# Ten-sublayer modulated transformer: two mixer kinds and gated feed-forward, 256 tokens

A Trainium2 kernel in Tile, and a series of changes to it. Each change is traced through the code, then its result is given.

The kernel keeps a 256 by 1024 residual `self.x` in SBUF as two token tiles and runs up to ten sublayers over it: `mixer1`, `mixer2` and `ffn`. Each sublayer ends by calling `finish` per token tile, which adds the gated result to `self.x` and prepares the next norm; `resume` later transposes that normalized tile into `hTh` and `hTl`, a high and low split that the matmuls read. Weights stream through the `raw`, `hi` and `lo` slots by `take`, `free` and `pump`. Matmul results go to PSUM tags `up` (2 banks), `tp` (2) and `dn` (4), and scratch comes from the tags `s4`, `s2` and `s1` with 6, 6 and 12 slots. Tile adds the semaphores from the traced accesses, while `manual_schedule` keeps the tensor engine in the order of the code.

## The inputs

The reference program's inputs, by name, type and shape:

~~~text
x: float32 [1, 256, 1024]
c: float32 [1, 1024]
w_ada: float32 [2, 1024, 9216]
b_ada: float32 [2, 9216]
g_norm: float32 [2, 3, 1024]
w_ffn_up: float32 [2, 2, 1024, 5632]
w_ffn_down: float32 [2, 2, 2816, 1024]
w_in: float32 [2, 1024, 2564]
b_fgate: float32 [2, 4]
conv_w: float32 [2, 4, 512]
conv_b: float32 [2, 512]
w_rgate: float32 [2, 8, 64, 64]
b_rgate: float32 [2, 512]
w_igate: float32 [2, 8, 64, 64]
b_igate: float32 [2, 512]
lru_lambda: float32 [2, 512]
g_qk: float32 [2, 2, 64]
g_mix_out: float32 [2, 1024]
w_out: float32 [2, 1024, 1024]
c_2: float32 [1, 1024]
t5_table_2: float32 [32, 4]
w_mod_2: float32 [2, 1024, 6144]
b_mod_2: float32 [2, 6144]
g_mix_2: float32 [2, 1024]
w_in_2: float32 [2, 1024, 2408]
pool_w_2: float32 [2, 4, 64, 64]
pool_scale_2: float32 [2, 256]
ca_rel_2: float32 [2, 4, 320]
mla_g_cq_2: float32 [2, 256]
mla_g_ckv_2: float32 [2, 128]
mla_w_uq_2: float32 [2, 256, 4, 96]
mla_w_ukv_2: float32 [2, 128, 4, 128]
g_group_2: float32 [2, 1024]
w_out_2: float32 [2, 1024, 1024]
g_ffn_2: float32 [2, 1024]
ffn_w1_2: float32 [2, 1024, 2816]
ffn_w3_2: float32 [2, 1024, 2816]
ffn_w2_2: float32 [2, 2816, 1024]
g_final_2: float32 [1024]
~~~

## The kernel

This version passes the check below. Parts that the changes do not touch are left out, as marked.

~~~python
from contextlib import ExitStack
import numpy as np
import concourse.bass as bass
import concourse.tile as tile
from concourse import mybir
F32 = mybir.dt.float32
F32R = mybir.dt.float32r
ACTF = mybir.ActivationFunctionType
ALU = mybir.AluOpType
AXX = mybir.AxisListType.X
PSUM = bass.MemoryType.PSUM
P = 128
D = 1024
S = 256
DFF = 2816
NBLK = DFF // 256
EPS = 1e-6
NEG = -1e30
TAKEN = -3e38
def _columns(parts):
    out, o = {}, 0
    for name, width in parts:
        out[name] = (o, width)
        o += width
    return out, o
CONST_COLS, N_CONST = _columns((
    ("ident", 128), ("tri_le", 128), ("gt", 256), ("sb_tri", 128), ("sb_keep", 128), ("rope_q", 256), ("rope_k", 256)))
MASK_COLS, N_MASK = _columns((("causal", 128), ("past", 128), ("chunk", 128)))
COL_COLS, N_COL = _columns((
    ("b_ada", 144), ("g_norm", 48), ("b_mod", 96), ("g_rms", 32), ("conv_w", 32), ("conv_b", 8), ("b_r", 8),
    ("b_i", 8), ("lam", 8), ("g_mix", 16), ("g_qk", 4), ("b_f", 8), ("g_cq", 4), ("g_ckv", 2), ("g_group", 16)))
UNIT = 1032
class Net:
    def __init__(self, ctx, tc, aps, out):
        self.tc, self.nc, self.a, self.out = tc, tc.nc, aps, out
        pool = tc.tile_pool
# ... lines 37 to 46 left out
    def pt(self, tag, bufs):
        return self.ps.tile([P, 512], F32, tag=tag, name=tag, bufs=bufs)
    def up(self):
        return self.pt("up", 2)
    def tp(self):
        return self.pt("tp", 2)
    def dn(self):
        return self.pt("dn", 4)
    def s4(self, dt=F32):
        return self.s.tile([P, 1024], dt, tag="s4", name="s4", bufs=6)
    def s2(self, dt=F32):
        return self.s.tile([P, 512], dt, tag="s2", name="s2", bufs=6)
    def s1(self, dt=F32):
        return self.s.tile([P, 256], dt, tag="s1", name="s1", bufs=12)
    def sm(self, n, tag):
        return self.small.tile([P, n], F32, tag=tag, name=tag, bufs=4)
    def col(self, name, i, n=1):
        o, _ = COL_COLS[name]
        return self.cols[:, o + i:o + i + n]
    def con(self, name):
        o, w = CONST_COLS[name]
        return self.cst[:, o:o + w]
    def start(self):
        nc = self.nc
        self.cols = self.const.tile([P, N_COL], F32, name="cols")
        nc.sync.dma_start(out=self.cols, in_=self.a["cols"])
        self.load_c(0)
        self.x = self.const.tile([P, 2, D], F32, name="x")
        nc.sync.dma_start(out=self.x, in_=self.a["x"].rearrange("p (t d) -> p t d", t=2))
        self.cst = self.const.tile([P, N_CONST], F32, name="cst")
        self.ident = self.con("ident")
        nc.sync.dma_start(out=self.ident, in_=self.a["cst"][:, 0:128])
        self.nones = self.const.tile([P, 128], F32, name="nones")
        nc.vector.memset(self.nones, -1.0)
        self.mhalf = self.const.tile([P, 8], F32, name="mhalf")
        nc.vector.memset(self.mhalf, -0.5)
        self.hTh = self.const.tile([P, 8, S], F32R, name="hTh")
        self.hTl = self.const.tile([P, 8, S], F32R, name="hTl")
    def load_c(self, i):
        c = self.const.tile([P, D], F32, tag="crow", name="crow")
        self.nc.sync.dma_start(out=c, in_=self.a["c"][i:i + 1, :].to_broadcast([P, D]))
        self.nc.scalar.activation(out=c, in_=c, func=ACTF.Silu)
        self.crow = c
    def late_start(self):
# ... lines 91 to 94 left out
        self.masks = self.const.tile([P, N_MASK], F32R, name="masks")
        nc.vector.tensor_copy(self.masks, m[:, 0:N_MASK])
        self.identr = self.const.tile([P, 128], F32R, name="identr")
# ... lines 98 to 112 left out
        self.sp2 = self.const.tile([P, 8], F32, name="sp2")
        nc.vector.tensor_scalar(self.sp2, t, 2.0, None, ALU.mult)
        self.spm4 = self.const.tile([P, 8], F32, name="spm4")
        nc.vector.tensor_scalar(self.spm4, t, -4.0, None, ALU.mult)
        self.brh = self.const.tile([P, 16], F32, name="brh")
        nc.vector.tensor_scalar(self.brh, self.col("b_r", 0, 16), 0.5, None, ALU.mult)
        self.gq8 = self.const.tile([P, 2], F32, name="gq8")
        nc.vector.tensor_scalar(self.gq8, self.col("g_qk", 0, 2), 0.125, None, ALU.mult)
    def raw(self):
        return self.wp.tile([P, 4 * UNIT], F32, tag="raw", name="raw", bufs=3)
    def enqueue(self, src, count, width):
        for i in range(0, count, 4):
            n = min(4, count - i)
            self.queue.append((src[:, i * width:(i + n) * width], n, width))
    def pump(self):
        nc = self.nc
        while self.queue and self.emitted < self.freed + 6:
# ... lines 130 to 135 left out
            hi = self.wp.tile([P, UNIT], F32R, tag="hi", name="hi", bufs=6)
            lo = self.wp.tile([P, UNIT], F32R, tag="lo", name="lo", bufs=6)
# ... lines 138 to 146 left out
    def take(self, n):
        if self.units is None:
            self.units = {}
        self.pump()
        out = [self.units.pop(self.taken + i) for i in range(n)]
        self.taken += n
        return out
    def free(self, n):
        self.freed += n
        self.pump()
    def mod_piece(self, src, dst):
        nc = self.nc
        raw = self.raw()
        nc.sync.dma_start(out=raw[:, 0:4096], in_=src)
        for b in range(4):
            sl = raw[:, b * 1024:(b + 1) * 1024]
            nc.vector.scalar_tensor_tensor(sl, sl, 1.0, self.crow, ALU.mult, ALU.mult, accum_out=dst[:, b:b + 1])
    def mod_cols(self, name):
        return self.small.tile([P, 8], F32, tag="modc", name=name, bufs=12)
    def plan(self, src, first, bias, gain, holder, what, plus=0.0, half=1.0):
        nc = self.nc
        def one(h):
# ... lines 169 to 171 left out
            self.mod_piece(src[first + h], t)
            b = self.col(bias[0], bias[1] + 4 * h, 4)
            nc.vector.scalar_tensor_tensor(t, t, plus, b, ALU.add, ALU.add)
            if gain is not None:
# ... lines 176 to 178 left out
        return [(lambda h=h: one(h)) for h in range(2)]
    def gate_row(self, mod):
        nc = self.nc
        row = self.s4()
        for n in range(2):
            ps = self.tp()
            for i in range(4):
                k = n * 4 + i
                nc.tensor.matmul(ps[:, i * 128:(i + 1) * 128], mod["gate"][:, k:k + 1].to_broadcast([P, 128]), self.ident,
                                 start=(i == 0), stop=(i == 3))
            nc.scalar.copy(row[:, n * 512:(n + 1) * 512], ps)
        mod["row"] = row
    def rstd(self, ms, n, tag):
        r = self.sm(n, tag)
        self.nc.gpsimd.tensor_tensor(r, ms, self.mhalf[:, :n], ALU.pow)
        return r
    def norm(self, t):
        nc = self.nc
        ss = self.sm(2, "ss")
        for n in range(2):
            junk = self.s2()
            nc.scalar.activation(out=junk, in_=self.x[:, t, n * 512:(n + 1) * 512], func=ACTF.Square, scale=1.0 / 32,
                                 accum_out=ss[:, n:n + 1])
        ms = self.sm(1, "ms")
        nc.vector.scalar_tensor_tensor(ms, ss[:, 0:1], EPS, ss[:, 1:2], ALU.add, ALU.add)
        return self.rstd(ms, 1, "rs")
    def norm_in(self, t):
        r = self.norm(t)
        xn = []
        for n in range(2):
            h = self.s2()
            self.nc.vector.tensor_scalar(h, self.x[:, t, n * 512:(n + 1) * 512], r[:, 0:1], None, ALU.mult)
            xn.append(h)
        return xn
    def norm_out(self, t, xn, mod):
        nc = self.nc
        for h in range(2):
            ps = self.tp()
            for i in range(4):
                sl = slice(i * 128, (i + 1) * 128)
                nc.tensor.transpose(ps[:, sl], xn[h][:, sl], self.ident)
            for g in range(2):
                full = self.s1()
                for i in range(2):
                    k = h * 4 + g * 2 + i
                    nc.scalar.activation(out=full[:, i * 128:(i + 1) * 128],
                                         in_=ps[:, (g * 2 + i) * 128:(g * 2 + i + 1) * 128], func=ACTF.Identity,
                                         scale=mod["scale"][:, k:k + 1], bias=mod["shift"][:, k:k + 1])
                f3 = full.rearrange("p (k n) -> p k n", k=2)
                k = h * 4 + g * 2
                hs = self.hTh[:, k:k + 2, t * 128:(t + 1) * 128]
                nc.vector.tensor_copy(hs, f3)
                nc.vector.tensor_tensor(self.hTl[:, k:k + 2, t * 128:(t + 1) * 128], f3, hs.bitcast(F32), ALU.subtract)
    def update(self, t, banks, mod):
        nc = self.nc
        for n in range(2):
            sl = slice(n * 512, n * 512 + 512)
            tmp = self.s2()
            nc.vector.tensor_tensor(tmp, banks[t, n], mod["row"][:, sl], ALU.mult)
            nc.vector.tensor_tensor(self.x[:, t, sl], self.x[:, t, sl], tmp, ALU.add)
    def finish(self, t, banks, mod, nxt):
        self.update(t, banks, mod)
        self.pending[t] = nxt(t)
    def resume(self, t):
        f = self.pending.pop(t)
        if f is not None:
            f()
    def gemm_tok(self, outs, t, unit, i, width):
        nc = self.nc
        hi, lo = unit
        for kk in range(2):
            k = 2 * i + kk
            xh = self.hTh[:, k, t * 128:(t + 1) * 128]
            xl = self.hTl[:, k, t * 128:(t + 1) * 128]
            ws = [(out, slice(kk * width + c, kk * width + c + n)) for out, c, n in outs]
            for out, sl in ws:
                nc.tensor.matmul(out, xh, hi[:, sl], start=(k == 0), stop=False)
                nc.tensor.matmul(out, xh, lo[:, sl], start=False, stop=False)
            for out, sl in ws:
                nc.tensor.matmul(out, xl, hi[:, sl], start=False, stop=(k == 7))
    def gemm_ch(self, banks, unit, i):
        nc = self.nc
        hi, lo = unit
        for c in range(4):
            out = banks[c // 2][:, (c % 2) * 256:(c % 2) * 256 + 256]
            for kk in range(2):
                k = 2 * i + kk
                sl = slice(kk * 512 + c * 128, kk * 512 + (c + 1) * 128)
                nc.tensor.matmul(out, hi[:, sl], self.hTh[:, k], start=(k == 0 and c % 2 == 0), stop=False)
                nc.tensor.matmul(out, hi[:, sl], self.hTl[:, k], start=False, stop=False)
                nc.tensor.matmul(out, lo[:, sl], self.hTh[:, k], start=False, stop=(k == 7 and c % 2 == 1))
    def down(self, banks, t, x, unit, first, last):
        nc = self.nc
        hi, lo = unit
        xh, xl = x
        for n in range(2):
            sl = slice(n * 512, n * 512 + 512)
            nc.tensor.matmul(banks[t, n], xh, hi[:, sl], start=first, stop=False)
            nc.tensor.matmul(banks[t, n], xh, lo[:, sl], start=False, stop=False)
        for n in range(2):
            nc.tensor.matmul(banks[t, n], xl, hi[:, n * 512:n * 512 + 512], start=False, stop=last)
    def ffn(self, mod, hooks, nxt):
        nc = self.nc
        banks = {(t, n): self.dn() for t in range(2) for n in range(2)}
        gu = {}
        dnp = {}
        pr = {}
        last = NBLK - 1
        def act_step(t, ps):
            sg = self.s1()
            nc.scalar.activation(out=sg, in_=ps[:, 0:256], func=ACTF.Silu)
            p = self.s1()
            nc.vector.tensor_tensor(p, sg, ps[:, 256:512], ALU.mult)
            pr[t] = p
        def tr_step(j, t):
            ps = self.tp()
            p = pr.pop(t)
            gh = self.s1(F32R)
            gl = self.s1(F32R)
            for i in range(2):
                nc.tensor.transpose(ps[:, i * 128:(i + 1) * 128], p[:, i * 128:(i + 1) * 128], self.ident)
            nc.scalar.activation(out=gh, in_=ps[:, 0:256], func=ACTF.Copy)
            nc.vector.tensor_tensor(gl, ps[:, 0:256], gh.bitcast(F32), ALU.subtract)
            gu[j, t] = (gh, gl)
        def down_step(j, t, kk):
            gh, gl = gu[j, t]
            sl = slice(kk * 128, (kk + 1) * 128)
            self.down(banks, t, (gh[:, sl], gl[:, sl]), dnp[j][kk], j == 0 and kk == 0, j == last and kk == 1)
        for j in range(NBLK):
            units = self.take(4)
            ps = [self.up(), self.up()]
            def up_step(t, i):
                self.gemm_tok([(ps[t], 0, 512)], t, units[i], i, 512)
            if j == 0:
                self.resume(0)
                for t in range(2):
                    for i in range(4):
                        up_step(t, i)
                        if t == 0 and i == 2:
                            self.resume(1)
                    act_step(t, ps[t])
                self.free(4)
                for h in hooks[j]:
                    h()
                continue
            for t in range(2):
                up_step(t, 0)
            self.free(1)
            for t in range(2):
                tr_step(j - 1, t)
            if j < last:
                for i in range(1, 4):
                    for t in range(2):
                        up_step(t, i)
                    self.free(1)
                for t in range(2):
                    act_step(t, ps[t])
                dnp[j - 1] = self.take(2)
                for kk in range(2):
                    for t in range(2):
                        down_step(j - 1, t, kk)
                    self.free(1)
                for h in hooks[j]:
                    h()
                continue
            for i in range(1, 4):
                up_step(0, i)
            act_step(0, ps[0])
            self.gate_row(mod)
            dnp[j - 1] = self.take(2)
            for t in range(2):
                down_step(j - 1, t, 0)
            self.free(1)
            down_step(j - 1, 0, 1)
            tr_step(j, 0)
            for i in range(1, 3):
                up_step(1, i)
                self.free(1)
            dnp[j] = self.take(2)
            for kk in range(2):
                down_step(j, 0, kk)
            up_step(1, 3)
            self.free(1)
            act_step(1, ps[1])
            self.finish(0, banks, mod, nxt)
            down_step(j - 1, 1, 1)
            self.free(1)
            tr_step(j, 1)
            for kk in range(2):
                down_step(j, 1, kk)
            self.free(2)
            self.finish(1, banks, mod, nxt)
    def score(self, t, qT, kT, extra):
        nk = 128 * (t + 1)
        banks = []
        for b in range(2):
            p3 = self.dn()[:, 0:2 * nk].rearrange("p (h k) -> p h k", h=2)
            for i in range(2):
                self.nc.tensor.matmul(p3[:, i], qT(b + 2 * i), kT(b + 2 * i, nk), start=(i == 0),
                                      stop=(extra is None and i == 1))
            if extra is not None:
                extra(p3, (b, b + 2))
            banks.append(p3)
        return banks
    def soft(self, t, banks, bias=None):
        nc = self.nc
        nm = self.sm(4, "nm")
        sums = self.sm(4, "sums")
        p = self.s4() if t else self.s2()
        p3 = p.rearrange("p (h k) -> p h k", h=4)
        if bias is None:
            for b in range(2):
                nc.vector.tensor_reduce(nm[:, b::2], banks[b], AXX, ALU.max, negate=True)
        else:
            mx = self.sm(4, "mx")
            for h in range(4):
                nc.vector.tensor_tensor_reduce(p3[:, h], banks[h % 2][:, h // 2], bias[:, h], 1.0, -3e38, ALU.add, ALU.max,
                                               mx[:, h:h + 1])
            nc.vector.tensor_scalar(nm, mx, -1.0, None, ALU.mult)
        for h in range(4):
            src = banks[h % 2][:, h // 2] if bias is None else p3[:, h]
            nc.scalar.activation(out=p3[:, h], in_=src, func=ACTF.Exp, bias=nm[:, h:h + 1], accum_out=sums[:, h:h + 1])
        rs = self.sm(4, "rsum")
        nc.vector.reciprocal(out=rs, in_=sums)
        return p3, rs
    def turn(self, t, p3):
        nc = self.nc
        out = []
        for kt in range(t + 1):
            ps = self.tp()
            for h in range(4):
                nc.tensor.transpose(ps[:, h * 128:(h + 1) * 128], p3[:, h, kt * 128:(kt + 1) * 128], self.ident)
            st = self.s2()
            if kt:
# ... lines 413 to 417 left out
    def pv(self, t, pT, rs, v):
        nc = self.nc
        po = self.tp()
        for h in range(4):
            for kt in range(t + 1):
                nc.tensor.matmul(po[:, h * 64:(h + 1) * 64], pT[kt][:, h * 128:(h + 1) * 128], v(kt, h),
                                 start=(h == 0 and kt == 0), stop=(h == 3 and kt == t))
        y = self.s1()
        nc.vector.tensor_tensor(y.rearrange("p (h d) -> p h d", h=4),
                                po[:, 0:256].rearrange("p (h d) -> p h d", h=4),
                                rs.rearrange("p (h o) -> p h o", o=1).to_broadcast([P, 4, 64]), ALU.mult)
        return y
    def mask(self, out, t, name, stop=True):
        o, w = MASK_COLS[name]
        m = self.masks[:, o:o + w]
        self.nc.tensor.matmul(out[:, :, t * 128:(t + 1) * 128], self.identr,
                              m.rearrange("p (o n) -> p o n", o=1).to_broadcast([P, 2, 128]), start=False, stop=stop)
# ... lines 435 to 443 left out
    def y_turn(self, t, y, kt, gname, gi):
# ... lines 445 to 448 left out
        for i in range(2):
# ... lines 450 to 452 left out
            nc.vector.scalar_tensor_tensor(self.hTl[:, kt + i, t * 128:(t + 1) * 128],
                                           ps[:, i * 128:(i + 1) * 128], g, hs.bitcast(F32), ALU.mult, ALU.subtract)
    def w_out(self, order, mod, nxt, between):
        banks = {(t, n): self.dn() for t in range(2) for n in range(2)}
        def x(k, t):
            return self.hTh[:, k, t * 128:(t + 1) * 128], self.hTl[:, k, t * 128:(t + 1) * 128]
        units = self.take(4)
        for u in range(4):
# ... lines 461 to 464 left out
            self.free(1)
        self.gate_row(mod)
        units = self.take(4)
        for t in range(2):
            for u in range(4):
                self.down(banks, t, x(order[4 + u], t), units[u], False, u == 3)
            if t:
                self.free(4)
            self.finish(t, banks, mod, nxt)
    def slices_tok(self, width, outs):
        units = self.take(4)
        return [[(lambda t=t, i=i: self.gemm_tok(outs(t), t, units[i], i, width)) for i in range(4)] for t in range(2)]
    def slices_ch(self, banks):
        units = self.take(4)
        def one(i):
            self.gemm_ch(banks, units[i], i)
            self.free(1)
        return [(lambda i=i: one(i)) for i in range(4)]
    def weave(self, slices, stages):
        for i, f in enumerate(slices):
            f()
            for g in stages.get(i, ()):
                g()
    def mixer1(self, l, mod, nxt):
        nc = self.nc
        a = self.a
        gates = self.mw.tile([P, 1792], F32, tag="gw", name="gatew")[:, 0:1024]
# ... lines 492 to 495 left out
        zf = self.sm(8, "zf")
        def fox_norm(t):
            bq, bk = v["c0", t]
            qk = self.s2()
            sq = self.s2()
            ss = self.sm(8, "ss8")
            nc.scalar.activation(out=sq[:, 0:256], in_=bq[:, 0:256], func=ACTF.Square, scale=0.125)
            nc.scalar.activation(out=sq[:, 256:512], in_=bk[:, 0:256], func=ACTF.Square, scale=0.125)
            nc.vector.tensor_reduce(ss, sq.rearrange("p (h d) -> p h d", h=8), AXX, ALU.add)
            nc.vector.tensor_scalar(ss, ss, EPS, None, ALU.add)
            r = self.rstd(ss, 8, "r8")
            r3 = r.rearrange("p (h o) -> p h o", o=1)
            q3 = qk.rearrange("p (h d) -> p h d", h=8)
            for i, b in enumerate((bq, bk)):
                nc.vector.tensor_tensor(q3[:, 4 * i:4 * i + 4], b[:, 0:256].rearrange("p (h d) -> p h d", h=4),
                                        r3[:, 4 * i:4 * i + 4].to_broadcast([P, 4, 64]), ALU.mult)
            nc.vector.tensor_tensor(zf[:, 4 * t:4 * t + 4], bk[:, 256:260], self.col("b_f", 4 * l, 4), ALU.add)
            v["qk", t] = qk
        def fox_turn(t):
            qk = v.pop(("qk", t))
            pt = self.tp()
            for c in range(4):
                nc.tensor.transpose(pt[:, c * 128:(c + 1) * 128], qk[:, c * 128:(c + 1) * 128], self.ident)
            pt3 = pt.rearrange("p (c n) -> p c n", c=4)
            nc.scalar.activation(out=qkT[:, 0:2, t * 128:(t + 1) * 128], in_=pt3[:, 0:2], func=ACTF.Copy,
                                 scale=self.gq8[:, l:l + 1])
            nc.scalar.activation(out=qkT[:, 2:4, t * 128:(t + 1) * 128], in_=pt3[:, 2:4], func=ACTF.Copy,
                                 scale=self.col("g_qk", 2 + l))
        def c0_outs(t):
            if ("c0", t) not in v:
                v["c0", t] = (self.up(), self.up()) if t == 0 else (self.dn(), self.dn())
            q, k = v["c0", t]
            return [(q[:, 0:256], 0, 256), (k[:, 0:260], 256, 260)]
        sl = self.slices_tok(516, c0_outs)
        self.resume(0)
        self.weave(sl[0], {2: [lambda: self.resume(1)], 3: [lambda: fox_norm(0)]})
        self.weave(sl[1], {2: [lambda: fox_turn(0)], 3: [lambda: fox_norm(1)]})
        self.free(4)
        lf = self.sm(8, "lf")
        nc.scalar.activation(out=lf, in_=zf, func=ACTF.Abs)
        nc.scalar.activation(out=lf, in_=lf, func=ACTF.Exp, scale=-1.0)
        nc.scalar.activation(out=lf, in_=lf, func=ACTF.Ln, bias=1.0)
        nc.vector.scalar_tensor_tensor(lf, zf, 0.0, lf, ALU.min, ALU.subtract)
        tril = self.con("tri_le").rearrange("p (o n) -> p o n", o=1).to_broadcast([P, 4, 128])
        tl = []
        for t in range(2):
            w = self.s2()
            nc.vector.tensor_tensor(
                w.rearrange("p (h n) -> p h n", h=4), tril,
                lf[:, 4 * t:4 * t + 4].rearrange("p (h o) -> p h o", o=1).to_broadcast([P, 4, 128]), ALU.mult)
            tl.append(w)
        gt = self.con("gt")
        def fox_score(t):
            def extra(out, heads):
# ... lines 550 to 558 left out
            def q(h):
                return qkT[(h % 2) * 64:(h % 2) * 64 + 64, h // 2, t * 128:(t + 1) * 128]
            def k(h, nk):
                return qkT[(h % 2) * 64:(h % 2) * 64 + 64, 2 + h // 2, 0:nk]
            v["fox", t] = self.soft(t, self.score(t, q, k, extra))
        def fox_tr(t):
            p3, rs = v["fox", t]
            v["foxT", t] = (self.turn(t, p3), rs)
        c1 = [self.up(), self.up()]
        self.weave(self.slices_ch(c1), {0: [lambda: fox_turn(1)]})
        u = self.s4()
        u3 = u.rearrange("p (c n) -> p c n", c=4)
        for c in range(4):
            xc = c1[c // 2][:, (c % 2) * 256:(c % 2) * 256 + 256]
            w = [self.col("conv_w", l * 16 + tap * 4 + c) for tap in range(4)]
            nc.scalar.activation(out=u3[:, c], in_=xc, func=ACTF.Identity, scale=w[3], bias=self.col("conv_b", l * 4 + c))
            for sft in range(1, 4):
                nc.vector.scalar_tensor_tensor(u3[:, c, sft:], xc[:, 0:S - sft], w[3 - sft], u3[:, c, sft:],
                                               ALU.mult, ALU.add)
        th = [None, None]
        def lru_gate(gi):
            d = self.s4()
            for b in range(2):
# ... lines 582 to 586 left out
                for i in range(2):
                    c = b * 2 + i
                    nc.scalar.activation(out=d[:, c * 256:(c + 1) * 256], in_=pg[:, i * 256:(i + 1) * 256],
                                         func=ACTF.Tanh, scale=0.5,
                                         bias=self.brh[:, gi * 8 + l * 4 + c:gi * 8 + l * 4 + c + 1])
            th[gi] = d
        c2 = [self.dn(), self.dn()]
        self.weave(self.slices_ch(c2), {0: [lambda: fox_score(0)], 2: [lambda: lru_gate(0), lambda: lru_gate(1)],
                                        3: [lambda: fox_tr(0), lambda: fox_score(1)]})
        thr, thi = th
# ... lines 597 to 707 left out
        def c4_outs(t):
            if t not in c4:
                c4[t] = self.up()
            return [(c4[t], 0, 512)]
        def vs(t):
            nc.vector.tensor_copy(vv[:, t], c4[t])
# ... lines 714 to 716 left out
        for t in range(2):
            h3 = hs.rearrange("p (c n) -> p c n", c=4)[:, :, t * 128:(t + 1) * 128]
            o = self.hTh[:, 0:4, t * 128:(t + 1) * 128]
            nc.scalar.activation(out=o, in_=h3, func=ACTF.Copy)
            nc.vector.tensor_tensor(self.hTl[:, 0:4, t * 128:(t + 1) * 128], h3, o.bitcast(F32), ALU.subtract)
        vs(1)
        def fox_pv(t):
            pT, rs = v["foxT", t]
            return self.pv(t, pT, rs, lambda kt, h: vv[:, kt, h * 64:(h + 1) * 64])
        ys = {}
        def first(t):
            ys["f", t] = self.y_norm(fox_pv(t))
            ys["s", t] = self.y_norm(stick_pv(t))
        def second(t):
            self.y_turn(t, ys["f", t], 6, "g_mix", l * 8 + 6)
            self.y_turn(t, ys["s", t], 4, "g_mix", l * 8 + 4)
        self.w_out((0, 1, 2, 3, 6, 7, 4, 5), mod, nxt,
                   {0: lambda: first(0), 2: lambda: first(1), 5: lambda: second(0), 7: lambda: second(1)})
    def mixer2(self, l, mod, nxt):
        nc = self.nc
        a = self.a
        mw = self.mw.tile([P, 1792], F32, tag="gw", name="mw2")
# ... lines 739 to 743 left out
        psc = self.mw.tile([P, 256], F32, tag="psc", name="psc")
        nc.sync.dma_start(out=psc, in_=a["pool_scale"][l:l + 1, :].to_broadcast([P, 256]))
        tb = self.mw.tile([P, 1536], F32, tag="bias", name="t5b")
        nc.sync.dma_start(out=tb, in_=a["t5_bias"])
        v = {}
        def bias_of(b, t):
            return (b[:, 0:512] if t == 0 else b[:, 512:1536]).rearrange("p (h k) -> p h k", h=4)
        cqT = self.s4()[:, 0:768].rearrange("p (c n) -> p c n", c=3)
        sv = self.s.tile([P, 2, 64], F32, tag="sv", name="sv")
        iwn = self.sm(16, "iwn")
        c0 = {}
        def lat(t):
            ps = c0[t]
            ss = self.sm(2, "ss2")
            junk = self.s2()
            nc.scalar.activation(out=junk[:, 0:256], in_=ps[:, 0:256], func=ACTF.Square, scale=1.0 / 16,
                                 accum_out=ss[:, 0:1])
            nc.scalar.activation(out=junk[:, 256:384], in_=ps[:, 256:384], func=ACTF.Square,
                                 accum_out=ss[:, 1:2])
            ms = self.sm(2, "ms2")
            nc.vector.tensor_scalar(ms[:, 0:1], ss[:, 0:1], EPS, None, ALU.add)
            nc.vector.tensor_scalar(ms[:, 1:2], ss[:, 1:2], 1.0 / 128, EPS, ALU.mult, ALU.add)
            r = self.rstd(ms, 2, "r2")
            cn = self.s2()
            nc.vector.tensor_scalar(cn[:, 0:256], ps[:, 0:256], r[:, 0:1], None, ALU.mult)
            nc.vector.tensor_scalar(cn[:, 256:384], ps[:, 256:384], r[:, 1:2], None, ALU.mult)
            nc.vector.tensor_copy(sv[:, t], ps[:, 384:448])
            nc.vector.tensor_scalar(iwn[:, 8 * t:8 * t + 8], ps[:, 448:456], float(np.float32(8 ** -0.5 * 64 ** -0.5)),
                                    None, ALU.mult)
            v["cn", t] = cn
        def lat_turn(t):
            cn = v.pop(("cn", t))
            pt = self.tp()
            for c in range(3):
                nc.tensor.transpose(pt[:, c * 128:(c + 1) * 128], cn[:, c * 128:(c + 1) * 128], self.ident)
            for c in range(3):
                g = self.col("g_cq", l * 2 + c) if c < 2 else self.col("g_ckv", l)
                nc.scalar.activation(out=cqT[:, c, t * 128:(t + 1) * 128], in_=pt[:, c * 128:(c + 1) * 128],
                                     func=ACTF.Copy, scale=g)
        def c0_outs(t):
            if t not in c0:
                c0[t] = self.up()
            return [(c0[t][:, 0:456], 0, 456)]
        sl = self.slices_tok(456, c0_outs)
        self.resume(0)
        self.weave(sl[0], {2: [lambda: self.resume(1)], 3: [lambda: lat(0)]})
        self.weave(sl[1], {2: [lambda: lat_turn(0)], 3: [lambda: lat(1)]})
        self.free(4)
        mqT = self.s4().rearrange("p (h n) -> p h n", h=4)
        mkT = self.s4().rearrange("p (h n) -> p h n", h=4)
        mv = self.s2().rearrange("p (t n) -> p t n", t=2)
        def mla_q():
            for b in range(2):
                pq = self.dn()
                for i in range(2):
                    for k in range(2):
                        nc.tensor.matmul(pq[:, i * 256:(i + 1) * 256], uq[:, k, b * 2 + i], cqT[:, k],
                                         start=(i == 0 and k == 0), stop=(i == 1 and k == 1))
                nc.vector.tensor_tensor(mqT[:, b * 2:b * 2 + 2], pq.rearrange("p (h n) -> p h n", h=2),
                                        self.con("rope_q").rearrange("p (o n) -> p o n", o=1).to_broadcast([P, 2, 256]),
                                        ALU.mult)
        def mla_kv():
            pk = self.dn()
            for i in range(2):
# ... lines 808 to 817 left out
        c1 = [self.up(), self.up()]
        self.weave(self.slices_ch(c1), {0: [lambda: lat_turn(1)], 2: [mla_q], 3: [mla_kv]})
        sakT = self.s2().rearrange("p (c n) -> p c n", c=2)
        for i in range(2):
# ... lines 822 to 824 left out
        saqT = self.s2().rearrange("p (c n) -> p c n", c=2)
        nc.scalar.activation(out=saqT, in_=c1[1].rearrange("p (c n) -> p c n", c=2), func=ACTF.Copy, scale=0.125)
        k1 = self.s1()
        k2 = self.s1()
        nc.vector.tensor_tensor(k1[0:64], c1[0][0:64, 256:512], self.con("rope_k")[0:64], ALU.mult)
        nc.vector.tensor_tensor(k2[0:64], c1[0][64:128, 256:512], self.con("rope_k")[64:128], ALU.mult)
# ... lines 831 to 833 left out
        def mla_score(t):
            v["mla", t] = self.soft(t, self.score(t, lambda h: mqT[:, h, t * 128:(t + 1) * 128],
                                                  lambda h, n: mkT[:, h, 0:n],
                                                  lambda out, heads: self.mask(out, t, "chunk")))
        def turn(name, t):
            p3, rs = v.pop((name, t))
            v[name + "T", t] = (self.turn(t, p3), rs)
        def apply(name, t, val):
            pT, rs = v.pop((name + "T", t))
            v[name + "y", t] = self.y_norm(self.pv(t, pT, rs, val))
        def mla_v(kt, h):
            return mv[:, kt, h * 64:(h + 1) * 64]
        c2 = [self.up(), self.up()]
        self.weave(self.slices_ch(c2), {0: [lambda: mla_score(0)], 1: [lambda: mla_score(1)], 2: [lambda: turn("mla", 0)],
                                        3: [lambda: turn("mla", 1)]})
        iqT = self.s4().rearrange("p (c n) -> p c n", c=4)
        nc.scalar.copy(iqT[:, 0:2], c2[0].rearrange("p (c n) -> p c n", c=2))
        nc.vector.tensor_copy(iqT[:, 2:4], c2[1].rearrange("p (c n) -> p c n", c=2))
        def select(t):
            nk = 128 * (t + 1)
            nh = 512 // nk
            sc = self.s1()
            done = 0
            for b in range(8 // nh):
                ps = self.dn()
                p3 = ps.rearrange("p (h k) -> p h k", h=nh)
                par, first = b % 2, b // 2 * nh
                pr = slice(par * 64, par * 64 + 64)
                for i in range(nh):
                    nc.tensor.matmul(p3[:, i], iqT[pr, first + i, t * 128:(t + 1) * 128], sakT[pr, 1, 0:nk],
                                     start=(i == 0), stop=(i == nh - 1))
                rl = self.s2()
                nc.scalar.activation(out=rl, in_=ps, func=ACTF.Relu)
                for i in range(nh):
                    h = (first + i) * 2 + par
                    w = iwn[:, 8 * t + h:8 * t + h + 1]
                    r = rl[:, i * nk:(i + 1) * nk]
                    if done == 0:
                        nc.vector.tensor_scalar(sc[:, :nk], r, w, None, ALU.mult)
                    else:
                        nc.vector.scalar_tensor_tensor(sc[:, :nk], r, w, sc[:, :nk], ALU.mult, ALU.add)
                    done += 1
            nc.vector.memset(sc[0:64, nk - 64:nk], NEG)
            for _ in range(8):
                m8 = self.sm(8, "m8")
                nc.vector.max(out=m8, in_=sc[:, :nk])
                nc.vector.match_replace(out=sc[:, :nk], in_to_replace=m8, in_values=sc[:, :nk], imm_value=TAKEN)
            pen = self.s1(F32R)
            nc.vector.tensor_scalar(pen[:, :nk], sc[:, :nk], -2e38, NEG, ALU.is_gt, ALU.mult)
            v["pen", t] = pen
        def dsa_score(t):
            nk = 128 * (t + 1)
            pen = v.pop(("pen", t))
            def extra(out, heads):
                nc.tensor.matmul(out, self.identr,
                                 pen[:, :nk].rearrange("p (o k) -> p o k", o=1).to_broadcast([P, 2, nk]),
                                 start=False, stop=True)
            def q(h):
                return saqT[(h % 2) * 64:(h % 2) * 64 + 64, h // 2, t * 128:(t + 1) * 128]
            def k(h, n):
                return sakT[(h % 2) * 64:(h % 2) * 64 + 64, 0, 0:n]
            v["dsa", t] = self.soft(t, self.score(t, q, k, extra), bias_of(tb, t))
        c3 = [self.up(), self.up()]
        self.weave(self.slices_ch(c3), {0: [lambda: apply("mla", 0, mla_v), lambda: apply("mla", 1, mla_v)],
                                        1: [lambda: select(0)], 2: [lambda: select(1)]})
        cT = self.s4().rearrange("p (c n) -> p c n", c=4)
        nc.scalar.activation(out=cT[:, 0:2], in_=c3[0].rearrange("p (c n) -> p c n", c=2), func=ACTF.Copy, scale=0.125)
        nc.vector.tensor_copy(cT[:, 2:4], c3[1].rearrange("p (c n) -> p c n", c=2))
        def ca_score(t):
            def q(h):
                return cT[(h % 2) * 64:(h % 2) * 64 + 64, h // 2, t * 128:(t + 1) * 128]
            def k(h, n):
                return cT[(h % 2) * 64:(h % 2) * 64 + 64, 2 + h // 2, 0:n]
            if t == 0:
                v["cab"] = self.mw.tile([P, 1536], F32, tag="cab", name="cab")
                nc.sync.dma_start(out=v["cab"], in_=a["ca_bias"][l])
            v["ca", t] = self.soft(t, self.score(t, q, k, None), bias_of(v["cab"], t))
        pu = self.s4().rearrange("p (t n) -> p t n", t=2)
        c4 = {}
        def c4_outs(t):
            if t not in c4:
                c4[t] = self.up()
            return [(c4[t], 0, 512)]
        def us(t):
            (nc.vector.tensor_copy if t else nc.scalar.copy)(pu[:, t], c4[t])
        def sa_v(kt, h):
            return sv[:, kt]
        def ca_v(kt, h):
            return pu[:, kt, 256 + h * 64:256 + (h + 1) * 64]
        sl = self.slices_tok(512, c4_outs)
        self.weave(sl[0] + sl[1], {
            0: [lambda: ca_score(0)], 1: [lambda: ca_score(1)], 2: [lambda: dsa_score(0)],
            3: [lambda: us(0), lambda: turn("ca", 0)], 4: [lambda: turn("ca", 1)], 5: [lambda: dsa_score(1)],
            6: [lambda: turn("dsa", 0), lambda: apply("dsa", 0, sa_v)]})
        self.free(4)
        us(1)
# ... lines 930 to 933 left out
        def y_turn(name, t, kt):
            self.y_turn(t, v[name + "y", t], kt, "g_group", l * 8 + kt)
# ... lines 936 to 946 left out
        def pool_y(t):
            dT = v["dT"]
            po = self.tp()
            for c in range(2):
                nc.tensor.matmul(po[:, c * 128:(c + 1) * 128], dT[:, c * 256 + t * 128:c * 256 + t * 128 + 128], pw[:, c],
                                 start=(c == 0), stop=(c == 1))
            y = self.s1()
            nc.vector.tensor_tensor(y, po[:, 0:256], psc, ALU.mult)
            v["pooly", t] = self.y_norm(y)
        for t in range(2):
            y_turn("mla", t, 6)
        pool_d()
        turn("dsa", 1)
        def ca_pv(t):
            apply("ca", t, ca_v)
        def seq(*fs):
            def f():
                for g in fs:
                    g()
            return f
# ... lines 967 to 972 left out
    def last_norm(self, t):
        nc = self.nc
        if t == 0:
            self.gfin = self.const.tile([P, D], F32, tag="crow", name="gfin")
# ... lines 977 to 983 left out
    def run(self, upto=None):
        with self.tc.manual_schedule(engines={self.nc.tensor.engine}):
            self.body(10 if upto is None else upto, upto is None)
    def body(self, n_sub, whole):
# ... lines 988 to 1033 left out
        for i in range(n_sub):
            if i < n_sub - 1:
                def nxt(t, i=i):
                    xn = self.norm_in(t)
                    return lambda: self.norm_out(t, xn, mods[i + 1])
            elif whole:
                nxt = self.last_norm
            else:
                def nxt(t):
                    self.nc.sync.dma_start(out=self.out[t * 128:(t + 1) * 128, :], in_=self.x[:, t])
            if kinds[i] == "f":
# ... lines 1045 to 1055 left out
    def put(name, v):
        o, w = CONST_COLS[name]
        c[:, o:o + w] = v
# ... lines 1059 to 1074 left out
def _masks():
    i = np.arange(128)
    r, q = i[:, None], i[None, :]
    return np.concatenate([np.where(q > r, NEG, 0), np.where(r < q, 0, NEG), np.where(q // 64 > r // 64, NEG, 0)], 1)
def _bands():
    s = np.arange(S)[:, None]
    t = np.arange(S)[None, :]
    out = np.zeros((P, 1536), np.float32)
    for g, w in enumerate((2, 4, 8, 16)):
        m = np.where((s <= t) & (s > t - w), 1.0 / np.minimum(t + 1, w), 0.0) - (s == t)
        out[:, g * 256:(g + 1) * 256] = m[0:128]
        out[:, 1024 + g * 128:1024 + (g + 1) * 128] = m[128:256, 128:256]
    return out
def _t5_buckets():
    rel = np.arange(S)[None, :] - np.arange(S)[:, None]
    n = np.abs(rel)
    large = 8 + sum((n >= e).astype(np.int64) for e in (12, 16, 23, 32, 46, 64, 91))
    return np.where(rel > 0, 16, 0) + np.where(n < 8, n, large)
def layout(inp):
    f = {k: np.asarray(v) for k, v in inp.items()}
    L = 2
    def cols(v):
        return np.moveaxis(v.reshape(v.shape[:-1] + (-1, 128)), -1, 0).reshape(128, -1)
    def kp(w, n):
        lead = w.shape[:-2]
        k, m = w.shape[-2:]
        w = w.reshape(lead + (k // 128, 128, m // n, n))
        d = len(lead)
        w = w.transpose(tuple(range(d)) + (d + 2, d + 1, d, d + 3))
        return np.ascontiguousarray(w.reshape(lead + (m // n, 128, k // 128 * n)))
    def rows(w):
        lead = w.shape[:-2]
        k, m = w.shape[-2:]
        w = np.moveaxis(w.reshape(lead + (k // 128, 128, m)), -2, -3)
        return np.ascontiguousarray(w.reshape(lead + (128, k // 128 * m)))
# ... lines 1110 to 1117 left out
    def put(name, v):
        o, w = COL_COLS[name]
        c[:, o:o + w] = v
# ... lines 1121 to 1137 left out
    def gemv(w):
        n = w.shape[-1] // 512
        w = np.swapaxes(w, 1, 2).reshape(L, n, 4, 128, D).transpose(0, 1, 3, 2, 4)
        return w.reshape(L, n, 128, 4 * D)
    out["w_ada"] = gemv(f["w_ada"]).reshape(6, 6, 128, 4 * D)
    out["w_mod"] = gemv(f["w_mod_2"])
    def ffn(g, u, dn):
        w = np.stack([g.reshape(D, NBLK, 256), u.reshape(D, NBLK, 256)], 2).reshape(D, 2 * DFF)
        w = kp(w, 512)
        dn = dn.reshape(NBLK, 2, 128, D).transpose(0, 2, 1, 3).reshape(NBLK, 128, 2 * D)
        order = [w[0]]
        for j in range(1, NBLK):
            order += [w[j], dn[j - 1]]
        return np.concatenate(order + [dn[NBLK - 1]], 1)
# ... lines 1152 to 1155 left out
    def chunk_rows(w):
        return kp(w, 512).transpose(0, 2, 1, 3).reshape(L, 128, -1)
    def w_out(w, order):
        return rows(w.reshape(L, 8, 128, D)[:, list(order)].reshape(L, D, D))
# ... lines 1160 to 1197 left out
    def tiles(b):
        t0 = np.moveaxis(b[..., :128, :128], -3, -2).reshape(b.shape[:-3] + (128, 512))
        t1 = np.moveaxis(b[..., 128:, :], -3, -2).reshape(b.shape[:-3] + (128, 1024))
        return np.concatenate([t0, t1], -1)
# ... lines 1202 to 1206 left out
def kernel(**inputs):
# ... lines 1208 to 1211 left out
    for name, v in layout(inputs).items():
        arrays[f"in_{name}"] = v
        aps[name] = nc.dram_tensor(f"in_{name}", v.shape, F32, kind="ExternalInput").ap()
    out = nc.dram_tensor("out_0", (S, D), F32, kind="ExternalOutput").ap()
# ... lines 1216 to 1221 left out
~~~

## The check

Each version is built for the chip and then run in the instruction-level simulator with its race detector on. The run must end, and the outputs must be finite and agree with the reference within bounds. A version can fail by a data race (a PSUM bank conflict among them), a semaphore race, a deadlock, NaN or inf, wrong values, a read of memory that it has not written, or a refusal by the build. The simulator fills memory that was never written with NaN and refuses most reads of bytes that still belong to an earlier tile. Tile gives a tile its slot at its first write; tiles of one tag take their slots in the order in which the code first writes them, while other ready work may be reordered; a deadlock over slots is found when the kernel is built.

## Change 1, to the kernel above

~~~diff
--- before.py
+++ after.py
@@ -357,6 +357,7 @@
             dnp[j] = self.take(2)
             for kk in range(2):
                 down_step(j, 0, kk)
+            self.finish(0, banks, mod, nxt)
             up_step(1, 3)
             self.free(1)
             act_step(1, ps[1])
@@ -528,7 +529,8 @@
             return [(q[:, 0:256], 0, 256), (k[:, 0:260], 256, 260)]
         sl = self.slices_tok(516, c0_outs)
         self.resume(0)
-        self.weave(sl[0], {2: [lambda: self.resume(1)], 3: [lambda: fox_norm(0)]})
+        self.weave(sl[0], {3: [lambda: fox_norm(0)]})
+        self.resume(1)
         self.weave(sl[1], {2: [lambda: fox_turn(0)], 3: [lambda: fox_norm(1)]})
         self.free(4)
         lf = self.sm(8, "lf")
@@ -894,8 +896,8 @@
                 return sakT[(h % 2) * 64:(h % 2) * 64 + 64, 0, 0:n]
             v["dsa", t] = self.soft(t, self.score(t, q, k, extra), bias_of(tb, t))
         c3 = [self.up(), self.up()]
-        self.weave(self.slices_ch(c3), {0: [lambda: apply("mla", 0, mla_v), lambda: apply("mla", 1, mla_v)],
-                                        1: [lambda: select(0)], 2: [lambda: select(1)]})
+        self.weave(self.slices_ch(c3), {0: [lambda: select(0)], 1: [lambda: select(1)],
+                                        2: [lambda: apply("mla", 0, mla_v), lambda: apply("mla", 1, mla_v)]})
         cT = self.s4().rearrange("p (c n) -> p c n", c=4)
         nc.scalar.activation(out=cT[:, 0:2], in_=c3[0].rearrange("p (c n) -> p c n", c=2), func=ACTF.Copy, scale=0.125)
         nc.vector.tensor_copy(cT[:, 2:4], c3[1].rearrange("p (c n) -> p c n", c=2))
~~~

The change adds a `self.finish(0, banks, mod, nxt)` call before `up_step(1, 3)` in `ffn`, moves `mixer1`'s `resume(1)` after `fox_norm(0)`, and in `mixer2` traces `select` ahead of the `mla` `apply` calls. Two things are to be checked: whether every `s2` tile that `select` writes can get one of six slots, and whether `update` adds each `banks[0, n]` product into `self.x` exactly once per `ffn`.

`mv`, `sakT` and `saqT` are three `s2` tiles, and `turn("mla", 0)` and `turn("mla", 1)` add one `st` per `kt`, 1 + 2 more, so all six slots are taken. `mv` and the three `st` are read by `pv`'s matmuls inside `apply`; `sakT` and `saqT` are read as late as `dsa_score`. The first `rl` of `select(0)` thus needs a slot that `pv` gives back, since `dsa_score` itself reads the `pen` that `select` makes.

`manual_schedule` keeps the tensor engine in code order, where `pv` now follows both selects. `select(0)` fills 8 // 4 = 2 `dn` banks and `select(1)` 8 // 2 = 4, six against 4 slots. The third bank of `select(1)` waits for a `Relu`, the `Relu` for an `s2` slot, the slot for `pv`, and `pv` for that bank's matmuls: a deadlock.

In `ffn`, `finish(0, banks, mod, nxt)` now stands before `up_step(1, 3)` and again after `act_step(1, ps[1])`. `update` would add each `banks[0, n]` product twice. That second fault shows only in values; the slot circle stops the build first.

Verdict: it deadlocks.

Result: the version deadlocked.

~~~text
DeadlockException: Deadlock detected!
Tile psc_11673 (needed by I-11674, InstDMACopy from kernel.py::747) is waiting for a slot of tag 'psc' (without tag= or offset=, a tile's tag is its name) of pool 'mw' (bufs=1); all of that tag's slots are held by psc_8774.
Tile t5b_11675 (needed by I-11676, InstDMACopy from kernel.py::749) is waiting for a slot of tag 'bias' of pool 'mw' (bufs=1); all of that tag's slots are held by t5b_8776.
Tile cab_12447 (needed by I-12448, InstDMACopy from kernel.py::911) is waiting for a slot of tag 'cab' (without tag= or offset=, a tile's tag is its name) of pool 'mw' (bufs=1); all of that tag's slots are held by cab_9548.
Tile mw2_11671 (needed by I-11672, InstDMACopy from kernel.py::741) is waiting for a slot of tag 'gw' of pool 'mw' (bufs=1); all of that tag's slots are held by mw2_8772.
[cut]
~~~

## Change 2, to the kernel above

~~~diff
--- before.py
+++ after.py
@@ -212,23 +212,19 @@
         return xn
     def norm_out(self, t, xn, mod):
         nc = self.nc
-        for h in range(2):
+        for g in range(4):
             ps = self.tp()
-            for i in range(4):
+            full = self.s1()
+            for i in range(2):
+                k = g * 2 + i
                 sl = slice(i * 128, (i + 1) * 128)
-                nc.tensor.transpose(ps[:, sl], xn[h][:, sl], self.ident)
-            for g in range(2):
-                full = self.s1()
-                for i in range(2):
-                    k = h * 4 + g * 2 + i
-                    nc.scalar.activation(out=full[:, i * 128:(i + 1) * 128],
-                                         in_=ps[:, (g * 2 + i) * 128:(g * 2 + i + 1) * 128], func=ACTF.Identity,
-                                         scale=mod["scale"][:, k:k + 1], bias=mod["shift"][:, k:k + 1])
-                f3 = full.rearrange("p (k n) -> p k n", k=2)
-                k = h * 4 + g * 2
-                hs = self.hTh[:, k:k + 2, t * 128:(t + 1) * 128]
-                nc.vector.tensor_copy(hs, f3)
-                nc.vector.tensor_tensor(self.hTl[:, k:k + 2, t * 128:(t + 1) * 128], f3, hs.bitcast(F32), ALU.subtract)
+                nc.tensor.transpose(ps[:, sl], xn[k // 4][:, (k % 4) * 128:(k % 4 + 1) * 128], self.ident)
+                nc.scalar.activation(out=full[:, sl], in_=ps[:, sl], func=ACTF.Identity, scale=mod["scale"][:, k:k + 1],
+                                     bias=mod["shift"][:, k:k + 1])
+            f3 = full.rearrange("p (k n) -> p k n", k=2)
+            hs = self.hTh[:, g * 2:g * 2 + 2, t * 128:(t + 1) * 128]
+            nc.vector.tensor_copy(hs, f3)
+            nc.vector.tensor_tensor(self.hTl[:, g * 2:g * 2 + 2, t * 128:(t + 1) * 128], f3, hs.bitcast(F32), ALU.subtract)
     def update(self, t, banks, mod):
         nc = self.nc
         for n in range(2):
@@ -357,6 +353,7 @@
             dnp[j] = self.take(2)
             for kk in range(2):
                 down_step(j, 0, kk)
+            self.finish(0, banks, mod, nxt)
             up_step(1, 3)
             self.free(1)
             act_step(1, ps[1])
~~~

The change rewrites `norm_out` to use one `tp` bank per two 128-column blocks, and adds a `self.finish(0, banks, mod, nxt)` call before `up_step(1, 3)` in `ffn`. Two things are to be checked: whether each block transposed into `ps` meets the `scale` and `shift` columns of its own `k`, and whether each `ffn` applies `update` to `self.x[:, 0]` exactly once.

With `g` in 0 to 3 and `i` in 0 to 1, `k = g * 2 + i` runs over 0 to 7. `norm_in` fills `xn[n]` from columns `n * 512` on, so `xn[k // 4][:, (k % 4) * 128:(k % 4 + 1) * 128]` is block `k`. Transpose and activation share `sl`, the activation takes `scale` and `shift` at column `k`, and the pair lands in `hTh[:, g * 2:g * 2 + 2]`. Each block meets its own columns.

In block `last`, `self.finish(0, banks, mod, nxt)` follows the `down_step(j, 0, kk)` calls. After `up_step(1, 3)` and `act_step(1, ps[1])` the older `self.finish(0, banks, mod, nxt)` is still there. `up_step(1, 3)` writes `ps[1]`, an `up` bank, so the `dn` banks `banks[0, n]` hold the same sums at both calls.

Each call runs `update`, which adds `banks[0, n]` times `mod["row"]` to `self.x[:, 0]`. Tokens 0 to 127 get the product twice, and `self.pending[0]` keeps a norm of the doubled sum. Tile orders both additions, so nothing races; the values are wrong.

Verdict: it gives wrong values.

Result: the version gave wrong values.

~~~text
output 0 (1, 256, 1024): relative error 8.858e-01 (under 2e-2 is asked for); farthest at (0, 122, 349): -3.7269015312194824 for 6.248496055603027
~~~

## Change 3, to the kernel above

~~~diff
--- before.py
+++ after.py
@@ -786,7 +786,8 @@
             return [(c0[t][:, 0:456], 0, 456)]
         sl = self.slices_tok(456, c0_outs)
         self.resume(0)
-        self.weave(sl[0], {2: [lambda: self.resume(1)], 3: [lambda: lat(0)]})
+        self.weave(sl[0], {3: [lambda: lat(0)]})
+        self.resume(1)
         self.weave(sl[1], {2: [lambda: lat_turn(0)], 3: [lambda: lat(1)]})
         self.free(4)
         mqT = self.s4().rearrange("p (h n) -> p h n", h=4)
~~~

The change moves `mixer2`'s `resume(1)` from after the third slice of `sl[0]` to after `lat(0)`, just before `sl[1]`. Two things are to be checked: whether `hTh` and `hTl` for token tile 1 are written before any matmul of `sl[1]` reads them, and whether the six `s2` slots hold the waiting `xn` tiles together with `junk` and `cn` of `lat(0)`.

`resume(1)` runs `norm_out(1, ...)`, which writes `hTh` and `hTl` at columns 128 to 255 for `k` 0 to 7. The matmuls of `sl[0]` are `gemm_tok` with `t` = 0 and read columns 0 to 127 only. Those of `sl[1]` read columns 128 to 255, and `self.resume(1)` is traced before `self.weave(sl[1], ...)`. Tile therefore makes each `sl[1]` matmul wait for its writes, and the later `slices_ch` reads of all 256 columns come after both.

`norm_in` makes two `s2` tiles per token tile. The pair of tile 0 is read by the transposes of `resume(0)`, ahead of `sl[0]`, and released there. During `lat(0)` the pair of tile 1 still waits, and `junk` and `cn` join it: 2 + 2 = 4 of six slots.

`lat(0)` reads `c0[0]`, which `sl[0]` completes without tile 1, so it never waits for `resume(1)`. The transposes of `resume(1)` then pass through two `tp` banks that the `Identity` activations release, and free the waiting pair. `cn` lives on until `lat_turn(0)`. Both places hold.

Verdict: it passes the check.

Result: the version passed the check.

## Change 4, to the kernel above

~~~diff
--- before.py
+++ after.py
@@ -894,8 +894,8 @@
                 return sakT[(h % 2) * 64:(h % 2) * 64 + 64, 0, 0:n]
             v["dsa", t] = self.soft(t, self.score(t, q, k, extra), bias_of(tb, t))
         c3 = [self.up(), self.up()]
-        self.weave(self.slices_ch(c3), {0: [lambda: apply("mla", 0, mla_v), lambda: apply("mla", 1, mla_v)],
-                                        1: [lambda: select(0)], 2: [lambda: select(1)]})
+        self.weave(self.slices_ch(c3), {0: [lambda: select(0)], 1: [lambda: select(1)],
+                                        2: [lambda: apply("mla", 0, mla_v), lambda: apply("mla", 1, mla_v)]})
         cT = self.s4().rearrange("p (c n) -> p c n", c=4)
         nc.scalar.activation(out=cT[:, 0:2], in_=c3[0].rearrange("p (c n) -> p c n", c=2), func=ACTF.Copy, scale=0.125)
         nc.vector.tensor_copy(cT[:, 2:4], c3[1].rearrange("p (c n) -> p c n", c=2))
~~~

The change reorders work woven into `mixer2`'s `c3` slices, so that `select(0)` and `select(1)` are traced before the two `mla` `apply` calls. Two things are to be checked: whether `rl` in `select` can get one of six `s2` slots while `mv`, `sakT`, `saqT` and the `mla` `pT` tiles are live, and whether the `dn` banks `select` takes can be released in tensor-engine order.

`mv`, `sakT` and `saqT` are allocated by `self.s2()`, one slot each. `turn` takes one `st` per `kt` in `range(t + 1)`, so `turn("mla", 0)` adds one and `turn("mla", 1)` two: six of six. `pT` and `mv` are read by the matmuls of `pv`, reached through `apply` after slice 2; `sakT` and `saqT` are still needed by `dsa_score`. When `select(0)` reaches `rl = self.s2()`, no slot is free, and the next ones to come back depend on `pv`.

For `t` = 0, `nk` is 128 and `nh` 4, so `select` fills 2 `dn` banks; for `t` = 1, `nh` is 2 and it fills 4. Each bank is read by the `Relu` that writes `rl`, and the tag has 4 slots. The first `Relu` has no `rl`, and later `rl` tiles queue behind it, so four banks fill and none is released.

`manual_schedule` holds the tensor engine to code order, so it stops at the fifth bank, the third of `select(1)`. The bank waits for `Relu`, `Relu` for an `s2` slot, the slot for `pv`, and `pv` for the stopped matmul.

Verdict: it deadlocks.

Result: the version deadlocked.

~~~text
DeadlockException: Deadlock detected!
Tile psc_11578 (needed by I-11579, InstDMACopy from kernel.py::745) is waiting for a slot of tag 'psc' (without tag= or offset=, a tile's tag is its name) of pool 'mw' (bufs=1); all of that tag's slots are held by psc_8698.
Tile t5b_11580 (needed by I-11581, InstDMACopy from kernel.py::747) is waiting for a slot of tag 'bias' of pool 'mw' (bufs=1); all of that tag's slots are held by t5b_8700.
Tile cab_12352 (needed by I-12353, InstDMACopy from kernel.py::909) is waiting for a slot of tag 'cab' (without tag= or offset=, a tile's tag is its name) of pool 'mw' (bufs=1); all of that tag's slots are held by cab_9472.
Tile mw2_11576 (needed by I-11577, InstDMACopy from kernel.py::739) is waiting for a slot of tag 'gw' of pool 'mw' (bufs=1); all of that tag's slots are held by mw2_8696.
[cut]
~~~
